# A change to a kernel

A Trainium2 kernel in Tile. Each change is traced through the code before it is run; then its result is given, and at the end why.

## The inputs

From the reference program:

~~~python
D_MODEL = 1024
BATCH = 1
SEQ = 2048
DEPTH = 1
HEAD_DIM = D_MODEL // 16
ATTN_HEADS = 6
ATTN_WIDTH = ATTN_HEADS * HEAD_DIM
ATTN_PATTERNS = ((128, 1), (512, 4), (2048, 16))
HEADS_PER_PATTERN = ATTN_HEADS // len(ATTN_PATTERNS)
CONV_GROUPS = 4
CONV_WIDTH = CONV_GROUPS * HEAD_DIM
CONV_TAPS = 31
LRU_HEADS = 6
LRU_WIDTH = LRU_HEADS * HEAD_DIM
LRU_CONV_TAPS = 4
LRU_C = 8.0
MIX_WIDTH = ATTN_WIDTH + CONV_WIDTH + LRU_WIDTH
D_FF = 4 * D_MODEL
RMS_EPS = 1e-6
LN_EPS = 1e-5
Q0 = 0
K0 = Q0 + ATTN_WIDTH
V0 = K0 + ATTN_WIDTH
CA0 = V0 + ATTN_WIDTH
CG0 = CA0 + CONV_WIDTH
LG0 = CG0 + CONV_WIDTH
LX0 = LG0 + LRU_WIDTH
IN_COLS = LX0 + LRU_WIDTH
kernel_name = "hymba_style_conv_dilattn_rglru_block"
_drawn_inputs = setup_inputs
def setup_inputs(seed: int = 0) -> dict:
    key = jax.random.key(seed)
    ks = jax.random.split(key, 20)
    n = jax.random.normal
    f32 = jnp.float32
    x = n(ks[0], (BATCH, SEQ, D_MODEL), f32)
    norm1_g = 1.0 + 0.02 * n(ks[1], (DEPTH, D_MODEL), f32)
    w_in = n(ks[2], (DEPTH, D_MODEL, IN_COLS), f32) * D_MODEL ** -0.5
    conv_dw_w = n(ks[3], (DEPTH, CONV_TAPS, CONV_WIDTH), f32) * CONV_TAPS ** -0.5
    conv_dw_b = 0.02 * n(ks[4], (DEPTH, CONV_WIDTH), f32)
    conv_ln_g = 1.0 + 0.02 * n(ks[5], (DEPTH, CONV_WIDTH), f32)
    conv_ln_b = 0.02 * n(ks[6], (DEPTH, CONV_WIDTH), f32)
    lru_conv_w = n(ks[7], (DEPTH, LRU_CONV_TAPS, LRU_WIDTH), f32) * LRU_CONV_TAPS ** -0.5
    lru_conv_b = 0.02 * n(ks[8], (DEPTH, LRU_WIDTH), f32)
    blk = LRU_WIDTH // LRU_HEADS
    lru_wa = n(ks[9], (DEPTH, LRU_HEADS, blk, blk), f32) * blk ** -0.5
    lru_ba = 0.02 * n(ks[10], (DEPTH, LRU_WIDTH), f32)
    lru_wx = n(ks[11], (DEPTH, LRU_HEADS, blk, blk), f32) * blk ** -0.5
    lru_bx = 0.02 * n(ks[12], (DEPTH, LRU_WIDTH), f32)
    a_c = jax.random.uniform(ks[13], (DEPTH, LRU_WIDTH), f32, 0.9, 0.999)
    a0 = a_c ** (1.0 / LRU_C)
    lru_lambda = jnp.log(a0) - jnp.log1p(-a0)
    w_out = n(ks[14], (DEPTH, MIX_WIDTH, D_MODEL), f32) * MIX_WIDTH ** -0.5
    norm2_g = 1.0 + 0.02 * n(ks[15], (DEPTH, D_MODEL), f32)
    w_up = n(ks[16], (DEPTH, D_MODEL, D_FF), f32) * D_MODEL ** -0.5
    w_down = n(ks[17], (DEPTH, D_FF, D_MODEL), f32) * D_FF ** -0.5
    final_g = 1.0 + 0.02 * n(ks[18], (D_MODEL,), f32)
    return {"x": x, "norm1_g": norm1_g, "w_in": w_in, "conv_dw_w": conv_dw_w, "conv_dw_b": conv_dw_b,
            "conv_ln_g": conv_ln_g, "conv_ln_b": conv_ln_b, "lru_conv_w": lru_conv_w, "lru_conv_b": lru_conv_b,
            "lru_wa": lru_wa, "lru_ba": lru_ba, "lru_wx": lru_wx, "lru_bx": lru_bx, "lru_lambda": lru_lambda,
            "w_out": w_out, "norm2_g": norm2_g, "w_up": w_up, "w_down": w_down, "final_g": final_g}
def setup_inputs(seed=0):
    import zlib
    import numpy as np
    out = dict(_drawn_inputs(seed))
    spreads = {}
    factors = {'norm1_g': 5.126,
     'conv_dw_b': 31.836,
     'conv_ln_g': 59.464,
     'conv_ln_b': 64.0,
     'lru_ba': 21.866,
     'lru_bx': 43.41,
     'norm2_g': 10.456,
     'final_g': 25.334,
     'lru_conv_b': 5.156}
    for name, (base, spread) in spreads.items():
        noise = np.random.default_rng([zlib.crc32(name.encode()), seed]).standard_normal(out[name].shape)
        drawn = base * np.exp(spread * noise) if base else spread * noise
        out[name] = __import__('jax').numpy.asarray(drawn.astype(out[name].dtype))
    for name, factor in factors.items():
        out[name] = (out[name] * factor).astype(out[name].dtype)
    return out
~~~

## The kernel

This version passes the check below. Parts that the changes do not touch are left out, as marked.

~~~python
import numpy as np
import concourse.bass as bass
import concourse.tile as tile
from concourse import mybir
F32 = mybir.dt.float32
F32R = mybir.dt.float32r
AF = mybir.ActivationFunctionType
OP = mybir.AluOpType
PSUM = bass.MemoryType.PSUM
P = 128
D = 1024
S = 2048
HS = 1024
NB = 512
KT = D // P
F = 4096
HD = 64
KH = KT // 2
# ... lines 19 to 26 left out
PATTERNS = ((128, 1), (512, 4), (2048, 16))
MASK = -1.0e30
LOW = -10_000_000
Q_T, K_T, V_T, CA_T, CG_T, LG_T, LX_T = 0, 3, 6, 9, 11, 13, 16
MIX_ORDER = [3, 4, 5, 6, 7, 0, 1, 2]
COLUMN_ORDER = ([11, 9, 12, 10, 0, 3, -1, 1, 4, 2, 5, 16, 13, 17, 14, 18, 15],
                [11, 9, 12, 10, 0, 3, 1, 4, 2, 5, 16, 13, 17, -1, 14, 18, 15])
# ... lines 34 to 40 stand in the diff
MOVING = {1: A11, 2: A12, 7: S3, 6: S2, 4: A22, 5: S1, 3: S4}
VEC = {}
_n = 0
for _name, _w in (("norm1_g", KT), ("norm2_g", KT), ("final_g", KT), ("conv_dw_w", 2 * TAPS), ("conv_dw_b", 2),
                  ("conv_ln_g", 2), ("conv_ln_b", 2), ("lru_conv_w", 3 * LTAPS), ("lru_conv_b", 3),
# ... lines 46 to 52 stand in the diff
    slopes = (2.0 ** (-8.0 * np.arange(1, 7) / 6)).astype(np.float32)
    i = np.arange(P)[:, None]
    j = np.arange(P)[None, :]
    for g, (window, dil) in enumerate(PATTERNS):
        if g < 2:
            prev, prev_ok = i + P - j, (i + P - j) <= window // dil
            own, own_ok = i - j, (i - j) >= 0
        else:
            same = (i // 64) == (j // 64)
            prev, prev_ok = 64 + (i % 64) - (j % 64), same
            own, own_ok = (i % 64) - (j % 64), same & ((i % 64) >= (j % 64))
        for h in range(2):
            s = slopes[2 * g + h]
            for n, (dist, ok) in enumerate(((prev, prev_ok), (own, own_ok))):
                bias = -s * (dil * dist).astype(np.float32)
                at = (2 * g + h) * 256 + n * P
                c[:, at:at + P] = np.where(ok, bias, np.float32(MASK))
    c[:, 6 * 256:] = np.eye(P, dtype=np.float32)
    return c
def body(tc, xt, w_in, w_v, w_out, w_up, w_down, vecs, lru_wa, lru_wx, consts, g_row, out, out_rows):
# ... lines 73 to 98 left out
        at = [0]
# ... lines 100 to 125 left out
    def mix_bank():
        return px.tile([P, NB], F32, name="mb", tag="mb")
    def conv_bank():
        return pc.tile([P, NB], F32, name="cb", tag="cb")
    def low():
        return tc.high_priority(offset=LOW)
    def first():
        return tc.high_priority()
# ... lines 134 to 143 left out
    xscr = tc.dram_tile([KT, P, S], F32, name="xscr")
# ... lines 145 to 148 left out
    gates_w = tc.dram_tile([3, P, 4 * P], F32, name="gates_w")
# ... lines 150 to 153 left out
    vec = cst.tile([P, VEC_N], F32, name="vec")
    nc.scalar.dma_start(vec, vecs)
# ... lines 156 to 161 left out
    warm_bank = conv_bank()
# ... lines 163 to 174 left out
    def v(name, i=0, n=1):
        at = VEC[name][0] + i
        return vec[:, at:at + n]
    def setup():
        for m, w in enumerate((lru_wa, lru_wx)):
            raw = wide_tile()[:, :3 * P]
            nc.gpsimd.memset(raw, 0.0)
            for t in range(3):
                for j in range(2):
                    nc.sync.dma_start(raw[j * HD:(j + 1) * HD, t * P + j * HD:t * P + (j + 1) * HD], w[2 * t + j])
            gh, gl = X(22)[:, m * 3 * P:(m + 1) * 3 * P], X(23)[:, m * 3 * P:(m + 1) * 3 * P]
            split(raw, gh, gl)
            for part, a in ((m, gh), (2 + m, gl)):
                nc.sync.dma_start(gates_w.rearrange("t p n -> p t n")[:, :, part * P:(part + 1) * P],
# ... lines 189 to 195 left out
        mark = len(nc.cur_bb.bb.instructions)
# ... lines 197 to 200 left out
        nc.vector.tensor_scalar(w[1], w[0], 2.0, None, op0=OP.add)
        nc.vector.reciprocal(w[1], w[1])
        nc.vector.tensor_tensor(w[0], w[0], w[1], OP.mult)
        nc.vector.tensor_tensor(w[1], w[0], w[0], OP.mult)
        nc.vector.memset(w[2], 1.0 / 19)
        for n in range(17, 0, -2):
            nc.vector.tensor_tensor(w[2], w[2], w[1], OP.mult)
            nc.vector.tensor_scalar(w[2], w[2], 1.0 / n, None, op0=OP.add)
        nc.vector.scalar_tensor_tensor(w[2], w[2], 2.0, w[0], op0=OP.mult, op1=OP.mult)
        nc.vector.tensor_scalar(w[3], lam, -1.0, 0.0, op0=OP.mult, op1=OP.max)
        nc.vector.tensor_add(w[2], w[2], w[3])
        nc.vector.tensor_scalar(w[3], w[2], 8.0, None, op0=OP.mult)
        nc.vector.tensor_scalar(w[4], w[2], -8.0, None, op0=OP.mult)
        for i in nc.cur_bb.bb.instructions[mark:]:
            if i.engine in late:
                tc.add_manual_dep(i, late[i.engine].name, mybir.DependencyInfo(
                    mybir.DependencyClass.NoSync, mybir.DependencyReason.DATA), reason="late")
    def split(raw, h, l, scale=None):
        if scale is None:
            nc.scalar.copy(h, raw)
            nc.vector.tensor_sub(l, raw, h.bitcast(F32))
        else:
            nc.scalar.activation(h, raw, AF.Copy, scale=scale)
            nc.vector.scalar_tensor_tensor(l, raw, scale, h.bitcast(F32), op0=OP.mult, op1=OP.subtract)
    def load_w(src, rest=None):
        n = src.shape[-1]
        raw = raw_tile()[:, :n]
        h, l = wide_ring()[:, :n], wide_ring()[:, :n]
        if rest is None:
            nc.sync.dma_start(raw, src)
            split(raw, h, l)
            return h, l
        def part(c, cast):
            nc.sync.dma_start(raw[:, c], src[:, c])
            cast(h[:, c], raw[:, c])
            nc.vector.tensor_sub(l[:, c], raw[:, c], h[:, c].bitcast(F32))
        part(slice(0, P), nc.vector.tensor_copy)
        rest.append(lambda: part(slice(P, n), nc.scalar.copy))
        return h, l
    def products(banks, w, n, a, first_, last_):
        wh, wl = w
        ah, al = a
        sl = slice(n * P, (n + 1) * P)
        for b, bank in enumerate(banks):
            cols = slice(b * NB, (b + 1) * NB)
            nc.tensor.matmul(bank, wh[:, sl], ah[:, cols], start=first_, stop=False)
        for b, bank in enumerate(banks):
            cols = slice(b * NB, (b + 1) * NB)
            nc.tensor.matmul(bank, wh[:, sl], al[:, cols], start=False, stop=False)
        for b, bank in enumerate(banks):
            cols = slice(b * NB, (b + 1) * NB)
            nc.tensor.matmul(bank, wl[:, sl], ah[:, cols], start=False, stop=last_)
    def sum_squares(sq, k, blk, src):
        cols = slice(blk * NB, (blk + 1) * NB)
        if k == 0:
            nc.scalar.activation(sq[:, cols], src, AF.Square)
        else:
            t = tmp_tile()
            if last_square[0] is None or k < 3:
                last_square[0] = nc.scalar.activation(t, src, AF.Square)
            else:
                nc.scalar.activation(t, src, AF.Square)
            nc.vector.tensor_add(sq[:, cols], sq[:, cols], t)
    def total(bank, ones, pair):
        h, l = pair
        with first():
# ... lines 267 to 269 left out
        nc.tensor.matmul(bank, ones_cr, pair[0], start=True, stop=False)
        nc.tensor.matmul(bank, ones_cr, pair[1], start=False, stop=True)
    def groups(tiles, first_pair, last_pair):
        out_, i = [], 0
        n = len(tiles)
        if first_pair:
            out_.append(tiles[:3])
            i = 3
        stop = n - 2 if last_pair else n
        while i < stop:
            out_.append(tiles[i:i + 1])
            i += 1
# ... lines 282 to 288 stand in the diff
        rest = None if len(acts) else []
        if not len(acts):
            acts.between = lambda: w.update({i: load_w(src(t, 0), rest) for i, t in enumerate(group)})
        for k in range(nk):
            while len(acts) < k + 1:
                acts.more()
            if hook is not None and k == hook[0]:
                hook[1]()
            if rest and not k:
                for b in range(2):
                    cols = slice(b * NB, (b + 1) * NB)
                    for x, y in ((0, 0), (0, 1), (1, 0)):
                        for i in range(len(group)):
                            nc.tensor.matmul(banks[i][b], w[i][x][:, :P], acts[0][y][:, cols], start=x + y == 0, stop=False)
            for i, t in enumerate(group if k or rest is None else ()):
# ... lines 304 to 310 stand in the diff
                rest.pop(0)()
            while len(acts) < (min(k + 2, nk) if k < 4 else nk):
                acts.more()
        for i, t in enumerate(group):
            evac(t, banks[i])
    last_x = [None]
    late = {}
    last_square = [None]
    def inproj(h, after=None):
        sq = row_tile()
        class Acts(list):
            between = None
            def more(self):
# ... lines 324 to 326 left out
                for blk in range(2):
                    cols = slice(blk * NB, (blk + 1) * NB)
# ... lines 329 to 335 left out
                    if h == 0 and 0 < k < 4:
                        late.update((i.engine, i) for i in nc.cur_bb.bb.instructions[-2:])
# ... lines 338 to 340 left out
                self.append((hh, ll))
        acts = Acts()
        if h:
            while len(acts) < KT:
# ... lines 345 to 347 left out
        def norm():
            for blk in range(2):
                cols = slice(blk * NB, (blk + 1) * NB)
                pair = [X((8 if h else 16) + i)[:, cols] for i in range(2)]
                split(sq[:, cols], *pair)
                bank = main_bank() if h else (mix_bank, conv_bank)[blk]()
                with first():
                    quarter_mean(bank, pair)
                    nc.scalar.activation(r1[:, cols], bank, AF.Sqrt, bias=eps_r, scale=MEAN)
                    nc.vector.reciprocal(r1[:, cols], r1[:, cols])
        gates = {}
        tok = slice(h * HS, (h + 1) * HS)
        ptok = slice(32 + h * HS, 32 + (h + 1) * HS)
        def evac(t, banks):
            z = z_tile()
            for b, bank in enumerate(banks):
                cols = slice(b * NB, (b + 1) * NB)
                r = r1[:, cols]
                zc = z[:, cols]
                if t < CA_T:
                    g = t % 3
                    src = bank
                    if g == 1:
                        zc = zc.rearrange("p (r s) -> p s r", r=4)
                        src = bank.rearrange("p (s r) -> p s r", r=4)
                        r = r.rearrange("p (s r) -> p s r", r=4)
                    elif g == 2:
                        zc = z.rearrange("p (r s) -> p s r", r=16)[:, b * 32:(b + 1) * 32, :]
                        src = bank.rearrange("p (s r) -> p s r", r=16)
                        r = r.rearrange("p (s r) -> p s r", r=16)
                    with first():
                        if t < K_T:
                            nc.vector.scalar_tensor_tensor(zc, src, HD ** -0.5, r, op0=OP.mult, op1=OP.mult)
                        else:
                            nc.vector.tensor_mul(zc, src, r)
                else:
                    with first():
# ... lines 385 to 391 left out
            elif t < LG_T:
                nc.scalar.activation(z, z, AF.Sigmoid)
# ... lines 394 to 399 left out
        def project_v():
            if h == 0:
                with tc.issue_after(last_x[0].ins):
                    nc.sync.dma_start(ident, consts[:, 6 * 256:])
            nc.sync.dma_start(rscr[tok].rearrange("(a n) -> a n", a=1), r1[0:1, :])
            rows = raw_tile()[0:8, 0:P]
            nc.sync.dma_start(rows, rscr[tok].rearrange("(c p) -> c p", p=P))
            bank = (main_bank if h else conv_bank)()
            nc.tensor.transpose(bank[:, 0:HS // P], rows, ident[0:8, 0:8])
            nc.scalar.copy(rcol[h], bank[:, :HS // P])
            for c0 in range(0, HS // P, 4):
                banks = [main_bank()[:, :VW] for _ in range(4)]
                for k in range(KT):
                    wh, wl = load_w(w_v[k])
                    ah, al = acts[k]
                    for i, bank in enumerate(banks):
                        c = slice((c0 + i) * P, (c0 + i + 1) * P)
                        nc.tensor.matmul(bank, ah[:, c], wh, start=k == 0, stop=False)
                        nc.tensor.matmul(bank, ah[:, c], wl, start=False, stop=False)
                        nc.tensor.matmul(bank, al[:, c], wh, start=False, stop=k == KT - 1)
                for i, bank in enumerate(banks):
                    c = c0 + i
                    if i % 2 == 0:
                        z = z_tile()
                    o = z[:, i % 2 * NB:i % 2 * NB + VW]
                    nc.vector.tensor_scalar(o, bank, rcol[h][:, c:c + 1], None, op0=OP.mult)
                    nc.sync.dma_start(vscr[h * HS + c * P:h * HS + (c + 1) * P, :], o)
        for n, grp in enumerate(cols_):
            if grp[0] < 0:
                project_v()
                continue
            if after is not None:
                after(n)
            src = lambda t, q: w_in[t if t < V_T else t - 3][:, q * NB:(q + 1) * NB]
            if n == 0:
                project(src, grp, acts, KT, evac, (3 if h else KT - 2, norm))
            else:
                project(src, grp, acts, KT, evac)
    def loads(h):
        return nc.gpsimd if h else nc.sync
    def stores(h):
        return nc.gpsimd if h else nc.sync
    def after_all(ins, earlier):
        for i in earlier:
            tc.add_manual_dep(ins, i.name, mybir.DependencyInfo(
                mybir.DependencyClass.NoSync, mybir.DependencyReason.DATA), reason="after")
    def conv_taps(t0, n, early, tiles=(0, 1)):
        tile_, q = wide_tile if early else mtile, nc.sync if early else nc.gpsimd
        us, ys = [], []
        for t in tiles:
            us.append(tile_())
            q.dma_start(us[-1][:, :n + 30], uscr[t][:, t0 + 2:t0 + n + 32])
            ys.append(tile_()[:, :n])
        yield 0
        yield 0
        for k in range(TAPS):
            for t, u, a in zip(tiles, us, ys):
                w = v("conv_dw_w", t * TAPS + k)
                if k == 0:
                    nc.vector.tensor_scalar(a, u[:, 0:n], w, v("conv_dw_b", t), op0=OP.mult, op1=OP.add)
                else:
                    nc.vector.scalar_tensor_tensor(a, u[:, k:k + n], w, a, op0=OP.mult, op1=OP.add)
# ... lines 462 to 464 left out
    def conv_norm(t0, yc, early):
# ... lines 466 to 469 left out
        mark = len(nc.cur_bb.bb.instructions)
        split(s, *pair)
        ready = nc.cur_bb.bb.instructions[mark:]
        yield 1.4
        yield 0
        bank = conv_bank()
        mark = len(nc.cur_bb.bb.instructions)
        total(bank, ones_cr, pair)
        if early:
            after_all(nc.cur_bb.bb.instructions[mark], ready)
# ... lines 480 to 488 left out
        mark = len(nc.cur_bb.bb.instructions)
        split(q0, *pair)
        ready = nc.cur_bb.bb.instructions[mark:]
        yield 1.4
        yield 0
        bank = conv_bank()
        mark = len(nc.cur_bb.bb.instructions)
        total(bank, ones_cr, pair)
        if early:
            after_all(nc.cur_bb.bb.instructions[mark], ready)
        yield 0
        nc.scalar.activation(s, bank, AF.Sqrt, bias=eps_l)
        nc.vector.reciprocal(s, s)
        yield 3.3
        for t, a in enumerate(yc):
            nc.vector.tensor_mul(a, a, s)
            nc.scalar.activation(a, a, AF.Silu, scale=v("conv_ln_g", t), bias=v("conv_ln_b", t))
        yield 1.4
        for t, a in enumerate(yc):
# ... lines 508 to 526 left out
    def lru_mixer(h):
        n = HS if h == 0 else NB
        early = {}
        if h == 0:
            early = dict(enumerate(work_pair(h)))
            for t in early:
                loads(h).dma_start(early[t].bitcast(F32), gates_w[t])
        for t0 in range(h * HS, (h + 1) * HS, n):
            for t in range(3):
                x = work(h)
                if t in early:
                    gw = early[t]
                else:
                    gw = mtile_r()
                asked = loads(h).dma_start(x[:, :n + 3], lscr[t][:, t0 + 29:t0 + n + 32])
# ... lines 542 to 548 stand in the diff
                    yield 0
                nc.vector.tensor_scalar(u, x[:, 0:n], v("lru_conv_w", t * LTAPS), v("lru_conv_b", t), op0=OP.mult, op1=OP.add)
                for k in range(1, LTAPS):
                    if k == 2:
                        yield 1.3
                    nc.vector.scalar_tensor_tensor(u, x[:, k:k + n], v("lru_conv_w", t * LTAPS + k), u, op0=OP.mult, op1=OP.add)
                yield 1.5
                r, i = work(h)[:, :n], work(h)[:, :n]
                split_ = []
                for c in range(0, n, NB):
                    mark = len(nc.cur_bb.bb.instructions)
                    split_.append(work_pair(h))
                    split(u[:, c:c + NB], *split_[-1])
                    ready = nc.cur_bb.bb.instructions[mark:]
# ... lines 563 to 570 stand in the diff
                            if h == 0 and c == 0:
                                after_all(gate.ins, ready)
                            nc.tensor.matmul(bank, wh, ul, start=False, stop=False)
                            nc.tensor.matmul(bank, wl, uh, start=False, stop=True)
                        nc.scalar.activation(dst[:, c:c + NB], bank, AF.Sigmoid, bias=v(name, t))
                    yield 0
                nc.vector.tensor_mul(u, u, i)
                gg = work(h)[:, :n]
                loads(h).dma_start(gg, gscr[t][:, t0:t0 + n])
# ... lines 580 to 584 left out
                nc.vector.scalar_tensor_tensor(r, i, 1.0, r, op0=OP.add, op1=OP.mult)
# ... lines 586 to 589 left out
                nc.vector.tensor_tensor_scan(i, a, u, init, OP.mult, OP.add)
# ... lines 591 to 598 left out
    def fetch_keys(h, g, bt, half):
        load = attn_loads(h).dma_start
        c0 = h * HS + bt * NB + half * 256
        back = (P, NB, HS)[g]
        own = slice(c0, c0 + 256)
# ... lines 604 to 606 left out
        for a in range(2):
            ap = slice(a * HD, (a + 1) * HD)
            load(raw[ap, :].rearrange("p (j n) -> p j n", j=2), zscr[Q_T + g][:, own].rearrange("(j p) n -> p j n", j=2))
        lows = []
        for j in range(2 if lead else 1):
            kl = mtile_r()[:, :width if lead else NB]
            lows.append(kl)
            rows = slice(j * HD, (j + 1) * HD)
            for a in range(2):
                dst = kl[a * HD:(a + 1) * HD, :].bitcast(F32)
                if g == 0 and lead:
                    load(dst, zscr[K_T + g][rows, c0 - lead:c0 + 256])
                elif lead:
                    at = c0 // back * back
                    src = zscr[K_T + g][rows, at - back:at + back].rearrange("p (b n) -> p b n", b=2)
                    load(dst.rearrange("p (b n) -> p b n", b=2), src[:, :, c0 - at:c0 - at + 256])
                else:
                    load(dst.rearrange("p (j n) -> p j n", j=2), zscr[K_T + g][:, own].rearrange("(j p) n -> p j n", j=2))
        vv = mtile()[:, :width]
        vc = slice(g * P, (g + 1) * P)
        if g == 0:
            load(vv.rearrange("p (b c) -> p b c", c=P), vscr[c0 - lead:c0 + 256, vc].rearrange("(b p) c -> p b c", p=P))
        else:
            for at, t in ((lead, 0),) + (((0, back),) if lead else ()):
                dst = vv[:, at:at + 256].rearrange("p (u c) -> p u c", u=2)
                if g == 1:
                    base = h * HS + bt * NB - t
                    src = vscr[base:base + NB, vc].rearrange("(s r) c -> s r c", r=4)
                    load(dst, src[:, 2 * half:2 * half + 2, :])
                else:
                    base = h * HS - t
                    src = vscr[base:base + HS, vc].rearrange("(s r e) c -> s r e c", r=8, e=2)
                    at_r = bt * 4 + half * 2
                    for e in range(2):
                        load(dst[e * HD:(e + 1) * HD], src[:, at_r:at_r + 2, e, :])
        return raw, lows, vv, lead
    def split_keys(raw, lows, vv, lead):
        qs = mtile_r()
        nc.scalar.copy(qs, raw)
        nc.vector.tensor_sub(qs[HD:, :], raw[HD:, :], qs[HD:, :].bitcast(F32))
        keys = []
        for kl in lows:
            kh = mtile_r()[:, :kl.shape[-1]]
            nc.scalar.copy(kh, kl.bitcast(F32))
            nc.vector.tensor_sub(kl, kl.bitcast(F32), kh.bitcast(F32))
            keys += [(kh, kl)] if lead else [(kh[:, j * 256:(j + 1) * 256], kl[:, j * 256:(j + 1) * 256]) for j in range(2)]
        return qs, keys, vv, lead
    def behind(ins, main):
        tc.add_manual_dep(ins, main.name, mybir.DependencyInfo(
# ... lines 656 to 672 left out
    held_engines = (mybir.EngineType.PE, mybir.EngineType.DVE, mybir.EngineType.Activation)
    def attention(h):
        queued = []
        def chain(i):
            if queued:
                tc.add_manual_dep(i.ins, queued[-1].name, mybir.DependencyInfo(
                    mybir.DependencyClass.NoSync, mybir.DependencyReason.DATA), reason="chain")
            queued.append(i.ins)
        sets = [(g, bt, half) for g in range(3) for bt in range(2) for half in range(2)]
# ... lines 682 to 686 left out
        bias = bias_of(0)
        if h == 0:
            behind(nc.cur_bb.bb.instructions[-1], last_square[0].ins)
# ... lines 690 to 692 left out
        qs, keys, vv, lead = split_keys(*got)
# ... lines 694 to 696 left out
        def batch_end(g, bt, ob):
            nonlocal outs
            if g < 2:
                o = mtile()[:, :NB]
                if g == 0:
                    copies = [lambda: nc.scalar.copy(o, ob)]
                else:
                    copies = [lambda: nc.scalar.copy(o.rearrange("p (s r) -> p r s", r=4), ob.rearrange("p (r s) -> p r s", r=4))]
                saves = [lambda: stores(h).dma_start(oscr[g][:, t0 + bt * NB:t0 + (bt + 1) * NB], o)]
            else:
# ... lines 707 to 709 left out
                copies = [lambda b=b, o=outs[b]: nc.scalar.copy(
# ... lines 711 to 713 left out
            if bt == 1:
                saves.append(lambda: store_stats(h, g))
# ... lines 716 to 720 left out
        def values():
            nonlocal ob
            if turned[0][2] == 0:
                ob = mix_bank()
            for g, bt, u, prev, before, own, p, vv in reversed(turned):
                sl = slice(u * P, (u + 1) * P)
                for at in ((0, before), (P, own)):
                    if at[0] or prev:
                        for j in range(2):
                            hp = slice(j * HD, (j + 1) * HD)
                            c = slice(at[1] + j * HD, at[1] + (j + 1) * HD)
                            q = slice(j * 256 + at[0], j * 256 + at[0] + P)
                            with first():
                                chain(nc.tensor.matmul(ob[hp, sl], vv[:, c], p[:, q], start=not (at[0] and prev), stop=at[0] > 0))
            g, bt, u = turned.pop()[:3]
            turned.clear()
            if u == 3:
                batch_end(g, bt, ob)
        for n, (g, bt, half) in enumerate(sets):
            for uu in range(2):
                u = half * 2 + uu
                run_done()
                own = lead + uu * P
                before = own - (P if g == 0 else 256)
                prev = before >= 0
                have = P if prev else uu * P
                unit = g * 8 + bt * 4 + u
                top = stat[h][:, 4 * unit:4 * unit + 2]
                tot = stat[h][:, 4 * unit + 2:4 * unit + 4]
                neg = ncol[h][:, 2 * unit:2 * unit + 2]
                s = conv_bank() if h else mix_bank()
                sb = mtile()[:, :NB]
                lo = 0 if prev else P
                for j in range(2):
                    sc = s[:, j * 256:(j + 1) * 256]
                    with first():
                        for i, kk in enumerate(keys[j]):
                            if prev and g:
# ... lines 759 to 775 stand in the diff
                yield 1.2
                if len(turned) == 2:
                    values()
                for j in range(2):
                    pj = sb[:, j * 256 + lo:j * 256 + 256]
                    nc.scalar.activation(pj, pj, AF.Exp, bias=neg[:, j:j + 1], accum_out=tot[:, j:j + 1])
                if uu == 0 and n + 1 < len(sets):
                    got = fetch_keys(h, *sets[n + 1])
                if uu and half and bt and g < 2:
                    bias = bias_of(g + 1)
                run_done()
                def turn(g=g, bt=bt, u=u, prev=prev, before=before, own=own, sb=sb, vv=vv):
                    pt = mix_bank()
                    with first():
                        for i in range(4):
                            if i % 2 or prev:
                                chain(nc.tensor.transpose(pt[:, i * P:(i + 1) * P], sb[:, i * P:(i + 1) * P], ident))
                    if prev:
                        nc.scalar.copy(sb, pt)
                    else:
                        for j in range(2):
                            nc.scalar.copy(sb[:, j * 256 + P:j * 256 + 256], pt[:, j * 256 + P:j * 256 + 256])
                    turned.append((g, bt, u, prev, before, own, sb, vv))
                if uu and n + 1 < len(sets):
                    qs, keys, vv, lead = split_keys(*got)
# ... lines 801 to 810 left out
    def store_stats(h, g):
        st = stat[h][:, 32 * g:32 * (g + 1)]
        dst = sscr[g][h * HS:(h + 1) * HS]
        if g == 0:
            stores(h).dma_start(dst.rearrange("(u p) f -> p u f", p=P), st.rearrange("p (u f) -> p u f", f=4))
        elif g == 1:
            stores(h).dma_start(dst.rearrange("(b s r) f -> s b r f", b=2, r=4), st.rearrange("p (b r f) -> p b r f", b=2, r=4))
        else:
            for e in range(2):
                stores(h).dma_start(dst.rearrange("(s u e) f -> e s u f", u=8, e=2)[e],
                                    st[e * HD:(e + 1) * HD].rearrange("p (u f) -> p u f", f=4))
    def combine(h):
# ... lines 823 to 827 left out
        top, tot = ml[:, 96:112], ml[:, 112:128]
        for j in range(2):
            for g in range(3):
                loads(h).dma_start(both[j * HD:(j + 1) * HD, g], sscr[g][t0:t0 + HS].rearrange("(c w) f -> c w f", w=16))
# ... lines 832 to 834 left out
        for j in range(2):
            jp = slice(j * HD, (j + 1) * HD)
            nc.vector.tensor_copy(m[jp], both[jp, :, :, j])
            nc.vector.tensor_copy(l[jp], both[jp, :, :, 2 + j])
        def wide(a):
            return a.unsqueeze(1).to_broadcast([P, 3, 16])
        nc.vector.tensor_max(top, m[:, 0, :], m[:, 1, :])
        nc.vector.tensor_max(top, top, m[:, 2, :])
        nc.vector.tensor_tensor(m, m, wide(top), OP.subtract)
        nc.scalar.activation(m, m, AF.Exp)
        yield 1.2
        nc.vector.tensor_tensor(l, l, m, OP.mult)
# ... lines 847 to 849 left out
        nc.vector.tensor_tensor(m, m, wide(tot), OP.mult)
        yield 1.2
        for g in range(3):
            for j in range(2):
                sent = stores(h).dma_start(wscr[g][j, t0:t0 + HS].rearrange("(c w) -> c w", w=16), m[j * HD:(j + 1) * HD, g, :])
                if h == 0:
                    after_all(sent.ins, rows_asked)
# ... lines 857 to 863 left out
        for b, g in parts:
            c = slice(t0 + b * NB, t0 + (b + 1) * NB)
            w = mtile()[:, :NB]
            asked = [loads(h).dma_start(w[j * HD:(j + 1) * HD, :], wscr[g][j:j + 1, c].to_broadcast([HD, NB])) for j in range(2)]
            o = mtile()[:, :NB]
            asked.append(loads(h).dma_start(o, oscr[g][:, c]))
            if h:
                for i in asked:
                    behind(i.ins, mains[mybir.EngineType.DVE])
            held.append((c, g, w, o))
# ... lines 874 to 883 left out
    def tick(share):
# ... lines 885 to 888 left out
        traced = nc.cur_bb.bb.instructions
        for i in traced[seen[0]:]:
            mains[i.engine] = i
        at = len(traced)
        cost = next(aside[0], None)
        for i in traced[at:]:
            if i.engine in held_engines and i.engine in mains:
                tc.add_manual_dep(i, mains[i.engine].name, mybir.DependencyInfo(
# ... lines 897 to 904 left out
    def lo(i):
# ... lines 906 to 908 left out
    def halves(raw, h, l):
        nc.scalar.copy(h, raw)
# ... lines 911 to 917 left out
    def act_load(h, m, n0, n1):
        i, t0 = ACTS[m] + n0, h * HS + m * NB
        k = MIX_ORDER[n0]
        dst = rounded[i // 4].rearrange("p (s b n) -> p s b n", s=4, b=2)[:, i % 4:i % 4 + n1 - n0, 1, :]
        nc.sync.dma_start(f32(dst), mscr[k:k + n1 - n0, :, t0:t0 + NB].rearrange("k p n -> p k n"))
    def act_split(m, n):
        i = ACTS[m] + n
        halves(f32(lo(i)), hi(i), lo(i))
# ... lines 926 to 934 left out
    def out_split(w, pairs):
        wh, wl = out_pair(w, pairs)
        halves(plain_w.pop(w), wh, wl)
    def out_matmuls(n, pairs, banks, ks):
        m, w = out_at(n)
        wh, wl = out_pair(w, pairs)
        bank = banks[n % 4]
# ... lines 942 to 971 left out
        at = [wraw[:, i * NB:(i + 1) * NB] for i in range(4)] + [plain[:, i * NB:(i + 1) * NB] for i in range(3)]
        return wraw, plain, at + ones[:1] + both[:4] + ones[1:] + both[4:], more, twos
    class Weights:
# ... lines 975 to 986 left out
        def first(self):
            halves(self.wraw[:, :HS], self.pairs[0], self.pairs[1])
# ... lines 989 to 1003 left out
    def sp_order():
        queued, mark = [], [len(nc.cur_bb.bb.instructions)]
# ... lines 1006 to 1014 left out
    def outproj(h, wts, banks, begun, twos):
        at, pairs = wts.at, wts.pairs
# ... lines 1017 to 1063 left out
        for n in range(16):
# ... lines 1065 to 1071 left out
            if 1 <= n < 4:
                mark = len(nc.cur_bb.bb.instructions)
                for i in range(*((0, 3), (3, 6), (6, 8))[n - 1]):
                    act_split(0, i)
                for i in nc.cur_bb.bb.instructions[mark:]:
                    if i.engine in settled:
                        tc.add_manual_dep(i, settled[i.engine].name, mybir.DependencyInfo(
# ... lines 1079 to 1104 left out
    def up(h, wts, banks, rest, prologue):
        sq, tiles = rest
        at = wts.at
# ... lines 1108 to 1110 left out
        def product(i, f, bank, fresh):
            wh, wl = wts.of(i, f)
# ... lines 1113 to 1311 left out
    def down(h, steps, banks, hooks):
# ... lines 1313 to 1320 left out
        z1, vv, z0 = (rp.tile([P, 4 * NB], F32, name=n) for n in ("z1", "v", "z0"))
# ... lines 1322 to 1325 left out
        def part(t, j):
            return t[:, j * NB:(j + 1) * NB]
        def tok(m):
            return slice(h * HS + m * NB, h * HS + (m + 1) * NB)
# ... lines 1330 to 1335 left out
        def squares(m, z, fresh):
            for j in range(4):
                if fresh and j == 0:
                    nc.scalar.activation(sq[m], part(z, j), AF.Square)
                else:
                    t = tmps[j % 2]
                    nc.scalar.activation(t, part(z, j), AF.Square)
# ... lines 1343 to 1345 left out
        def finish(m, zs, load=None):
# ... lines 1347 to 1349 left out
            for j in range(4):
                q = tmps[(j + 1) % 2]
                nc.scalar.activation(q, part(zs[-1], j), AF.Square)
# ... lines 1353 to 1358 left out
            bank = conv_bank()
# ... lines 1360 to 1368 left out
        def scaled(m, zs):
            r = sq[m]
            for dh in (1, 0):
                for j in range(4):
                    d = 4 * dh + j
                    y = part(zs[dh], j)
                    nc.vector.scalar_tensor_tensor(y, y, v("final_g", d), r, op0=OP.mult, op1=OP.mult)
                    if j % 2:
                        yield
                        for q in (j - 1, j):
                            nc.gpsimd.dma_start(out[4 * dh + q][:, tok(m)], part(zs[dh], q))
# ... lines 1380 to 1383 left out
        def last_aside(kp, x):
# ... lines 1385 to 1390 left out
            if (kp, x) in ((2, 1), (2, 3), (2, 7), (3, 5)):
                bank = mix_bank()
                turn(bank, vv, len(begun_rows))
                begun_rows.append(mtile()[:, :NB])
                nc.scalar.copy(begun_rows[-1], bank)
            if kp == 3 and x < 3 or (kp, x) == (4, 3):
                with first():
                    nc.vector.tensor_add(banks[x], banks[x], begun_rows[x])
            if kp == 1 and x % 2:
                j = x // 2
                nc.scalar.activation(part(u, j), part(u, j), AF.Copy, scale=v("final_g", j))
            elif (kp, x) == (3, 7):
                sums = conv_bank()
                for c in range(4):
                    nc.tensor.matmul(sums[:, c:c + 1], r[:, c * P:(c + 1) * P], ones_d[:, 0:1], start=True, stop=True)
                nc.scalar.copy(first_sums, sums[:, :4])
            elif kp in (4, 5, 6) and x == 4 or (kp, x) == (6, 7):
                c = len(kept_rows)
                kept_rows.append(mix_bank() if c < 3 else conv_bank())
                turn(kept_rows[c], u, c)
        def rows_done(c):
            col, tot = root[:, c:c + 1], root[:, 4 + c:5 + c]
            y = [mtile()[:, :NB] for _ in range(2)]
            with first():
                nc.scalar.activation(y[0], banks[c], AF.Square, accum_out=tot)
                nc.scalar.activation(col, tot, AF.Sqrt, scale=1.0 / D, bias=first_sums[:, c:c + 1])
                nc.vector.reciprocal(col, col)
                nc.vector.scalar_tensor_tensor(y[1], banks[c], col, g_rows, op0=OP.mult, op1=OP.mult)
                if c == 2:
                    nc.vector.tensor_scalar(y[0], kept_rows[c], col, None, op0=OP.mult)
            if c != 2:
                nc.scalar.activation(y[0], kept_rows[c], AF.Copy, scale=col)
            nc.sync.dma_start(out_rows[c][:, NB:], y[1])
            (nc.scalar if c == 3 else nc.gpsimd if c < 2 else nc.sync).dma_start(out_rows[c][:, :NB], y[0])
        upto = {"s load": 4, "s split": 2, "load": 6, "sum": 6, "split": 6}
        def ahead(g):
            for name, to, do in (("s load", 6, s_load), ("s split", 3, s_split), ("sum", 4, t_sum), ("split", 3, t_split), ("load", 6, t_load)):
                while upto[name] < min(g + to, 56):
                    do(upto[name])
                    upto[name] += 1
        def matmuls(g, j, kk):
            n, kp = divmod(g, 8)
            (sh, sl), (th, tl) = s_tiles(g), t_tiles(g)
            fresh = PRODUCTS[n] not in (2, 3)
            x = slice(kk * NB, (kk + 1) * NB)
            c = slice(kk * NB + j * P, kk * NB + (j + 1) * P)
            k0, k1 = kp + kk == 0, kp * 2 + kk == 15
# ... lines 1438 to 1441 left out
                nc.tensor.matmul(banks[j], sh[:, c], tl[:, x], start=False, stop=k1, **kw)
                return
            nc.tensor.matmul(banks[j], th[:, c], sh[:, x], start=fresh and k0, stop=False, **kw)
            nc.tensor.matmul(banks[j], th[:, c], sl[:, x], start=False, stop=False, **kw)
            nc.tensor.matmul(banks[j], tl[:, c], sh[:, x], start=False, stop=k1, **kw)
        def evac(i, j):
            if i == 1:
                nc.scalar.copy(part(u, j), banks[j])
            elif i == 7:
                nc.scalar.copy(part(vv, j), banks[j])
            elif i == 6:
                nc.vector.tensor_add(part(u, j), part(u, j), banks[j])
            else:
                z = {2: z0, 4: z1, 5: z0, 3: vv}[i]
                nc.vector.tensor_add(part(z, j), part(z, j), banks[j])
                if h and i == 5:
                    nc.vector.tensor_add(part(vv, j), part(vv, j), banks[j])
        def aside_of(n, kp):
            i = PRODUCTS[n]
# ... lines 1461 to 1468 left out
            elif i == 4:
                if kp == 1:
                    res_scale(z1, 1)
                elif kp == 2:
                    nc.vector.tensor_add(z1, z1, vv)
                elif kp == 7:
                    res_load(z0, 1, 1)
            elif i == 5:
                if kp == 1:
                    res_scale(z0, 1)
                elif kp == 2:
                    nc.vector.tensor_add(z0, z0, vv)
                elif kp == 3:
                    res_load(vv, 0, 1)
                elif kp == 5:
                    res_scale(vv, 0)
                elif kp == 6:
                    nc.vector.tensor_add(vv, vv, u)
        in_order = sp_order()
        for g in range(56):
# ... lines 1489 to 1495 left out
            for x in range(8):
                j, kk = divmod(x, 2) if edge else (x % 4, x // 4)
# ... lines 1498 to 1500 left out
                else:
                    matmuls(g, j, kk)
# ... lines 1503 to 1506 left out
                elif kp == 7 and kk:
                    with first():
# ... lines 1509 to 1511 left out
            if kp == 7:
                if i == 6:
                    nc.vector.tensor_add(vv, vv, u)
                elif i == 2:
                    chores.append(squares(0, z0, True))
                    nc.scalar.dma_start(yscr[:, :, tok(0)].rearrange("j p n -> p j n"), three(z0))
                elif i == 4:
                    chores.append(squares(1, z1, True))
                elif i == 5:
                    chores.append(finish(1, (z1, z0)))
# ... lines 1522 to 1526 left out
        return finish(0, (z1, vv), again)
# ... lines 1528 to 1531 left out
    with tc.issue_after(last_x[0].ins):
# ... lines 1533 to 1552 left out
    seen[0] = len(nc.cur_bb.bb.instructions)
    main = pool("banks", 1, PSUM, reuse_waits="tile")
    banks = [main.tile([P, NB], F32, name=f"bank{i}") for i in range(4)]
    banks = banks[taken[0] % 4:] + banks[:taken[0] % 4]
    begun = 0
    for h in range(2):
        wraw, plain, at, more, twos = low_tiles(h)
# ... lines 1560 to 1593 left out
        else:
            pairs = state_["pairs"]
            out_matmuls(0, pairs, banks, range(KT))
# ... lines 1597 to 1599 left out
            mark = len(nc.cur_bb.bb.instructions)
            for _ in range(3):
                next(tail)
            settled.update((i.engine, i) for i in nc.cur_bb.bb.instructions[mark:] if i.engine in held_engines)
# ... lines 1604 to 1606 left out
            out_matmuls(1, pairs, banks, range(KH, KT))
# ... lines 1608 to 1613 left out
_LAUNCH = (("xt", (KT, P, S)), ("w_in", (16, P, KT * P)), ("w_v", (KT, P, VW)), ("w_out", (KT, P, KT * P)), ("w_up", (NSET, P, 4 * NB)),
           ("w_down", (FT, P, D)), ("vecs", (P, VEC_N)), ("lru_wa", (6, HD, HD)), ("lru_wx", (6, HD, HD)),
           ("consts", (P, CONST_N)), ("g_row", (1, NB)))
def kernel(**inputs):
    import concourse.bacc as bacc
    from concourse.bass_utils import run_bass_kernel_spmd
    a = {k: np.asarray(x) for k, x in inputs.items()}
    def lhs(w, m):
# ... lines 1622 to 1627 stand in the diff
        "w_v": a["w_in"][0][:, V_T * P:CA_T * P].reshape(KT, P, VW),
# ... lines 1629 to 1635 stand in the diff
        "g_row": a["final_g"].reshape(1, D)[:, NB:],
    }
    arrays = {f"in_{k}": np.ascontiguousarray(x) for k, x in arrays.items()}
    nc = bacc.Bacc("TRN2", target_bir_lowering=False, num_devices=1, dynamic_dma_scratch_size=4096)
    args = [nc.dram_tensor(f"in_{n}", shape, F32, kind="ExternalInput").ap() for n, shape in _LAUNCH]
    out = nc.dram_tensor("out", (KT, P, S), F32, kind="ExternalOutput").ap()
    out_rows = nc.dram_tensor("out_rows", (NB // P, P, D), F32, kind="ExternalOutput").ap()
# ... lines 1643 to 1645 left out
    got = np.ascontiguousarray(r.results[0]["out"].reshape(D, S).T)
    got[HS:HS + NB] = r.results[0]["out_rows"].reshape(NB, D)
    return got.reshape(1, S, D)
~~~

## The check

Each version is built for the chip and then run in the instruction-level simulator with its race detector on. The run must end, and the outputs must be finite and agree with the reference within bounds. A version can fail by a data race, a semaphore race, a deadlock, NaN or inf, wrong values, a read of memory that it has not written, or a refusal by the build. The simulator fills memory that was never written with NaN and refuses most reads of bytes that still belong to an earlier tile. Tile gives a tile its slot at its first write; tiles of one tag take their slots in the order in which the code first writes them, while other ready work may be reordered; a deadlock over slots is found when the kernel is built.

## Change 1, to the kernel above

~~~diff
--- before.py
+++ after.py
@@ -34,7 +34,6 @@
 VW = 3 * P
 A11, A12, A22, S1, S2, S3, S4, A21 = range(8)
 OUT_SHARE, UP_SHARE, DOWN_SHARE = 0.7, 1.0, 1.0
-SCORES_AFTER = {4: (5, 0)}
 T_AT = ((2, 3), (16, 17), (8, 9), (10, 11), (12, 13), (14, 15))
 S_AT = ((0, 1), (4, 5), (6, 7), (18, 19), (20, 21), (22, 23))
 PRODUCTS = (1, 2, 7, 6, 4, 5, 3)
@@ -46,7 +45,8 @@
                   ("lru_ba", 3), ("lru_bx", 3), ("lru_lambda", 3)):
     VEC[_name] = (_n, _w)
     _n += _w
-VEC_N = _n
+SWAPPED_AT = _n
+VEC_N = _n + 3
 CONST_N = 6 * 256 + P
 def shape_constants():
     c = np.zeros((P, CONST_N), np.float32)
@@ -282,7 +282,6 @@
         if last_pair:
             out_.append(tiles[stop:])
         return out_
-    columns = {}
     def project(src, group, acts, nk, evac, hook=None):
         banks = [[main_bank() if i < 2 else mix_bank() for _ in range(2)] for i in range(len(group))]
         w = {}
@@ -304,7 +303,6 @@
                 if k % 4 == 0 and (k or i not in w):
                     w[i] = load_w(src(t, k // 4), None if k else rest)
                 products(banks[i], w[i], k % 4, acts[k], k == 0, k == nk - 1)
-                columns[t, k] = nc.cur_bb.bb.instructions[-1]
             while rest:
                 if len(rest) < len(group) and len(acts) < 2:
                     acts.more()
@@ -542,7 +540,10 @@
                 if h == 0:
                     rows_asked.append(asked.ins)
                 if t not in early:
-                    loads(h).dma_start(gw[:, :NB].bitcast(F32), gates_w[t])
+                    for j in range(2):
+                        jp = slice(j * HD, (j + 1) * HD)
+                        loads(h).dma_start(gw[jp, :256].bitcast(F32).rearrange("p (q n) -> p q n", q=4),
+                                           gates_w[t][jp].rearrange("p (q n) -> p q n", q=4)[:, :, jp])
                 u = work(h)[:, :n]
                 if h:
                     yield 0
@@ -563,8 +564,22 @@
                     yield 0.7
                     yield 0
                 for c, (uh, ul) in zip(range(0, n, NB), split_):
+                    heads = slice(0, HD), slice(HD, P)
+                    if h:
+                        gate_banks = conv_bank(), mix_bank()
+                        with first():
+                            for part, (y, to) in enumerate(((uh, 0), (ul, 0), (uh, 1))):
+                                for bank, jp in zip(gate_banks, heads):
+                                    nc.tensor.matmul(bank, gw[jp, to * P:(to + 1) * P], y[jp], start=part == 0, stop=part == 2)
+                        for m, (dst, name) in enumerate(((r, "lru_ba"), (i, "lru_bx"))):
+                            for j, (bank, jp) in enumerate(zip(gate_banks, heads)):
+                                at = heads[m]
+                                b = v(name, t) if j == m else vec[:, SWAPPED_AT + t:SWAPPED_AT + t + 1]
+                                nc.scalar.activation(dst[jp, c:c + NB], bank[at], AF.Sigmoid, bias=b[at])
+                        yield 0
+                        continue
                     for m, (dst, name) in enumerate(((r, "lru_ba"), (i, "lru_bx"))):
-                        bank = mix_bank() if h and m else conv_bank()
+                        bank = conv_bank()
                         wh, wl = (gw[:, part * P:(part + 1) * P] for part in (m, 2 + m))
                         with first():
                             gate = nc.tensor.matmul(bank, wh, uh, start=True, stop=False)
@@ -759,17 +774,11 @@
                                 kk = kk.rearrange("p (b n) -> p b n", b=2)[:, :, uu * P:(uu + 1) * P]
                             else:
                                 kk = kk[:, before:before + 256] if prev else kk[:, 0:256]
-                            score = nc.tensor.matmul(sc, qs[:, j * 256 + uu * P:j * 256 + (uu + 1) * P], kk, start=i == 0, stop=i == 1)
-                            if h == 0 and n in SCORES_AFTER and uu + j + i == 0:
-                                after_all(score.ins, [columns[SCORES_AFTER[n]]])
-                            chain(score)
-                    if j == 0 and (h == 0 and n == 4 and uu == 0):
-                        continue
-                    for i in range(0 if (h == 0 and n == 4 and uu == 0) else j, j + 1):
-                        src = s[:, i * 256:(i + 1) * 256] if prev else s[:, i * 256 + have:i * 256 + have + P]
-                        nc.vector.tensor_tensor_reduce(
-                            sb[:, i * 256 + lo:i * 256 + 256], src, bias[:, i * 256 + lo:(i + 1) * 256],
-                            1.0, -3.0e38, OP.add, OP.max, top[:, i:i + 1])
+                            chain(nc.tensor.matmul(sc, qs[:, j * 256 + uu * P:j * 256 + (uu + 1) * P], kk, start=i == 0, stop=i == 1))
+                    src = sc if prev else sc[:, have:have + P]
+                    nc.vector.tensor_tensor_reduce(
+                        sb[:, j * 256 + lo:j * 256 + 256], src, bias[:, j * 256 + lo:(j + 1) * 256],
+                        1.0, -3.0e38, OP.add, OP.max, top[:, j:j + 1])
                 if turn is not None:
                     turn()
                 nc.vector.tensor_scalar(neg, top, -1.0, None, op0=OP.mult)
@@ -1622,6 +1631,8 @@
         return w.reshape(KT, P, m, P).transpose(2, 1, 0, 3).reshape(m, P, KT * P)
     def chan(x):
         return x.reshape(-1, x.shape[-1] // P, P).transpose(2, 1, 0).reshape(P, -1)
+    upper, lower = (np.roll(chan(a[n][0]), HD, axis=0) for n in ("lru_ba", "lru_bx"))
+    swapped = np.concatenate([upper[:HD], lower[HD:]], axis=0)
     arrays = {
         "xt": a["x"][0].T.reshape(KT, P, S),
         "w_in": lhs(np.concatenate([a["w_in"][0][:, :V_T * P], a["w_in"][0][:, CA_T * P:]], axis=1), 16),
@@ -1629,7 +1640,7 @@
         "w_out": lhs(a["w_out"][0].reshape(KT, P, D)[MIX_ORDER].reshape(D, D), KT),
         "w_up": lhs(a["w_up"][0], FT).reshape(2, NSET, P, 2, NB)[[0, 1, 1, 0], :, :, [0, 1, 0, 1]].transpose(1, 2, 0, 3).reshape(NSET, P, 4 * NB),
         "w_down": a["w_down"][0].reshape(FT, P, D),
-        "vecs": np.concatenate([chan(a[n] if n == "final_g" else a[n][0]) for n in VEC], axis=1),
+        "vecs": np.concatenate([chan(a[n] if n == "final_g" else a[n][0]) for n in VEC] + [swapped], axis=1),
         "lru_wa": a["lru_wa"][0],
         "lru_wx": a["lru_wx"][0],
         "consts": shape_constants(),
~~~

### Trace

1. The hunks in order.
 - `SCORES_AFTER` is removed. `VEC_N` grows by 3 and `SWAPPED_AT` marks the new columns of `vec`.
 - `columns` and its recording in `project` are removed.
 - In `lru_mixer`, for a `t` not in `early`, the load of `gw` becomes two DMAs, one per 64-partition half, into `gw[jp, :256]`.
 - A new `if h:` branch uses one conv bank and one mix bank with K=64 matmuls and four Sigmoid activations per `c`. The other path always takes `conv_bank()`.
 - In `attention`, the special score order for `n == 4` goes, and each `j` is reduced after its own matmuls.
 - In `kernel`, `swapped` [128, 3] is appended to `vecs`.

2. `SCORES_AFTER` and `columns`: the readers were `n in SCORES_AFTER` and `columns[SCORES_AFTER[n]]`, and the diff deletes both. The edge that leaves is a NoSync ordering edge, so no data wait goes with it. No printed line still uses either name.

3. Size of `vec`: `VEC` sums to 8+8+8+62+2+2+2+12+3+3+3+3 = 116 columns, or 464 bytes; now it is 119, or 476 bytes. Both pad to 480 at 32 bytes, so the space does not move. `_LAUNCH` uses `VEC_N`, and the host array gains exactly `[swapped]`, 3 columns, so the shapes agree.

4. Are the swapped biases right? `chan(a["lru_ba"][0])` is [128, 3]. A roll by 64 puts channel 64..127 at partitions 0..63, and `upper[:HD]` takes those from `lru_ba`. For m=0, j=1 the input partitions are `heads[0]` = 0..63 and the head is the second, which matches. For m=1, j=0 the input is 64..127 and `lower[HD:]` holds `lru_bx` channels 0..63. This also matches.

5. The new load, h=1, t=0, j=1: the destination is `gw[64:128, 0:256]` as (q=4, n=64). The source is `gates_w[0][64:128]` as (q=4, n=128), columns 64..127. The blocks q are wa high, wx high, wa low, wx low, following `((m, gh), (2 + m, gl))` in `setup`. Thus columns 0..127 hold the high halves of both gates and 128..255 the low halves. The source is the diagonal block, since `raw[j * HD:..., t * P + j * HD:...]` receives `w[2 * t + j]`. Partitions are dim 0 on both sides.

6. The new matmuls with h=1: `gw[jp, to * P:(to + 1) * P]` is [64, 128] and `y[jp]` is [64, 512], giving [128, 512], one bank. The parts are high×high, high weight×`ul`, low weight×`uh`, three products. `start=part == 0` and `stop=part == 2` hold per bank, and each bank has its own group. Row tiles 0 and 64 may overlap in the array; the Trainium skill's PSUM page forbids different row tiles in one bank at a time, and here each goes to its own bank (`zip(gate_banks, heads)`). Bank j holds the a gate in partitions 0..63 and the x gate in 64..127, as step 4 assumed.

7. The activations: `dst[jp, c:c + NB]` from `bank[at]`, with 64 partitions starting at 0 or 64 on every operand. For j≠m the input and output starts differ. Each operand has its own start address, and the bias starts with the input. Destination halves 0..63 and 64..127 of both `r` and `i` are covered by j=0 and j=1, so `nc.vector.tensor_mul(u, u, i)` finds all bytes written.

8. Slots: could holding a conv bank while waiting for a mix bank form a cycle? Between the two `tile` calls and the last activation there is no yield, so no other generator's bank is requested inside that span. Earlier pt tiles in `mix_bank` are released by copies that come earlier in the code; `ob` may stay open across yields, as it did when this code already took one mix bank at h=1. The pool sizes are in omitted lines, so only this relative statement is possible; it shows no new mix demand.

9. Which `(h, t)` take the new load, and does every one of them take the new compute branch? The load is under `if t not in early`, the compute under `if h:`. The two conditions differ. For h=1, `early = {}`, so t=0,1,2 are all compact, and all three use the `if h:` branch. For h=0, `early = dict(enumerate(work_pair(h)))`.

10. How many entries has `early` at h=0? `work_pair(h)` is also spread as `split(u[:, c:c + NB], *split_[-1])` and unpacked as `(uh, ul)`, so it has two elements. The keys are 0 and 1. The loop is `for t in range(3)`.
 - t=0 and t=1: `gw = early[t]`, filled over its width by `loads(h).dma_start(early[t].bitcast(F32), gates_w[t])`, old layout.
 - t=2: `gw = mtile_r()`, then the compact load, writing only `gw[0:64, :256]` and `gw[64:128, :256]`.

11. h=0, t=2 continues. `if h:` is false, so the old loop runs: `wh, wl = (gw[:, part * P:(part + 1) * P] for part in (m, 2 + m))`. For m=0, `wh` is columns 0..127 and `wl` is 256..383; for m=1, `wh` is 128..255 and `wl` is 384..511. Before the change the load wrote `gw[:, :NB]`, all 512 columns. Now columns 256..511 have no writer: the tile is fresh from `mtile_r()` and no printed line between the load and the matmul touches `gw`. The hunk's lines replace that single load entirely.

12. The consequence: `nc.tensor.matmul(bank, wl, uh, start=False, stop=True)` reads 256 columns of `gw` that this tile never wrote. They are either NaN fill or bytes left from an earlier tile of the ring. Beyond that, `wh` at m=0 would hold [wa high | wx high] packed where a block-diagonal 128×128 matrix is expected, so even the first product would be wrong.

13. Attention: with `prev`, `src = sc`, 256 columns; else `sc[:, have:have + P]`. These equal the former slices for i=j. Matmuls for j=1 write the same bank that the j=0 reduce reads; Tile serialises same-bank accesses of two engines. All sets but n=4 at uu=0 with h=0 already ran in this form.

14. Weighing: the h=1 path is consistent in layout, bias and banks. The fault is at h=0, t=2, where the compact load meets the old reader; it is there on every schedule. The unwritten read comes before any wrong value can reach an output, and it concerns bytes that the tile has not written, so the forecast is that the simulator stops on that read.

Verdict before the run: it reads memory that it has not written, or goes out of bounds (chance of passing: 3 in 100).

### Result

The version read memory that it had not written, or went out of bounds.

~~~text
RuntimeError: Attempt to read data for sbuf tensor mr_2499 (id: 202) accessed memory that's potentially conflicting with
  - mr_2138 (line 524, 
~~~

## Trying a fix

Steps 10 to 12 found this. `mr_2499` is likely the `mtile_r()` tile of h=0, t=2, and the conflict with `mr_2138` is its unwritten columns 256..511. The message is cut after "line 524". That pass needs the full load back, because its reader keeps the four-block layout.

~~~diff
--- before.py
+++ after.py
@@ -540,5 +540,7 @@
                 if h == 0:
                     rows_asked.append(asked.ins)
-                if t not in early:
+                if h == 0 and t not in early:
+                    loads(h).dma_start(gw[:, :NB].bitcast(F32), gates_w[t])
+                elif h:
                     for j in range(2):
                         jp = slice(j * HD, (j + 1) * HD)
~~~

At h=0, t=2 all 512 columns of `gw` are written in the layout that the old loop reads, as before the change. At h=1 `early` is empty, so all three `t` still load compactly, and the `if h:` branch reads only columns 0..255. No tile is added. The remaining risk is the new h=1 branch, which the first fault may have hidden: its two banks held together, and its half-partition matmuls and activations. Steps 4 to 8 found these consistent. Chance of passing: 88 in 100.

The patched version passed the check.

The run confirms that the full load at h=0, t=2 ends the refused read and that the h=1 branch passes with it; the patched version was not run on a chip. The patch cures the fault and adds no ordering edge. It gives up the compact load for that one pass; the other place to mend would be the reader, which at h=0, t=2 could have been given the compact layout. The lines that define `mtile_r` are left out, so the match of `mr_2499` to the tile of h=0, t=2 is inferred; it is supported by the run, since the patch changes nothing but that tile's load. The new h=1 matmuls, biases and banks passed together, so none is proven alone.

## Why change 1 failed

The rule comes from the check: bytes that a tile has not written may still belong to the slot's earlier tile, and most reads of such bytes, this matmul's among them, are refused. Before the change, the one load of `gw[:, :NB]` wrote all 512 columns for every `t` outside `early`, so it did not matter that the load was guarded by `t` and the reader not at all. A chip would be harmed: bytes of another tile would be used as gate weights, and at m=0 `wh` would hold wa and wx side by side instead of a block-diagonal matrix (code; not run).

The trace in hindsight. Steps 9 to 12 decided it, and they hold. Step 12 left open "either NaN fill or bytes left from an earlier tile"; the message settles it as an earlier tile's bytes. Step 8 left the pool sizes open, since their lines are omitted, and claimed only that there is no new mix demand; the patched version was built and run with both banks taken at h=1. The compact load of step 5 stands at h=1 in the patched version, where `early` is empty and all three values of `t` take it. The reader of steps 4, 6 and 7 is unchanged there, and the check accepted the two together.

To carry over. When a change narrows a load and adds a new reader for the narrow layout, list for each loop case which load and which reader run, and check that their guards select the same cases.
